# A change to a kernel

A Trainium2 kernel in raw Bass for eight cores. Each change is traced through the code before it is run; then its result is given, and at the end why.

## The inputs

From the reference program:

~~~python
D_MODEL = 1024
BATCH = 8
SEQ = 8192
DEPTH = 1
DEC_BATCH = 32
DEC_SEQ = 2048
PAST_LEN = 128
MIX_WIDTH = D_MODEL
W_A = MIX_WIDTH // 2
W_B = MIX_WIDTH - W_A
HEAD_DIM = 64
N_HEADS_A = W_A // HEAD_DIM
N_HEADS_B = W_B // HEAD_DIM
CONV_A = 3
CONV_B = 31
RMS_EPS = 1e-6
LN_EPS = 1e-5
IN_COLS = 4 * W_A + 3 * W_B
SPLITS = (W_A, 2 * W_A, 3 * W_A, 4 * W_A, 4 * W_A + W_B, 4 * W_A + 2 * W_B)
kernel_name = "hybrid_gated_conv_conformer_encoder"
def setup_inputs(seed: int = 0) -> dict:
    key = jax.random.key(seed)
    ks = jax.random.split(key, 16)
    f32 = jnp.float32
    D = D_MODEL
    x_prompt = jax.random.normal(ks[0], (BATCH, SEQ, D), f32)
    x_sample = jax.random.normal(ks[1], (DEC_BATCH, DEC_SEQ, D), f32)
    c_prompt = jax.random.normal(ks[2], (BATCH, D), f32)
    c_sample = jax.random.normal(ks[3], (DEC_BATCH, D), f32)
    norm_g = 1.0 + 0.02 * jax.random.normal(ks[4], (DEPTH, D), f32)
    w_ada = jax.random.normal(ks[5], (DEPTH, D, 3 * D), f32) * (D ** -0.5)
    b_ada = 0.02 * jax.random.normal(ks[6], (DEPTH, 3 * D), f32)
    w_in = jax.random.normal(ks[7], (DEPTH, D, IN_COLS), f32) * (D ** -0.5)
    conv_a_w = jax.random.normal(ks[8], (DEPTH, CONV_A, W_A), f32) * (CONV_A ** -0.5)
    conv_b_w = jax.random.normal(ks[9], (DEPTH, CONV_B, W_B), f32) * (CONV_B ** -0.5)
    conv_b_b = 0.02 * jax.random.normal(ks[10], (DEPTH, W_B), f32)
    ln_g = 1.0 + 0.02 * jax.random.normal(ks[11], (DEPTH, W_B), f32)
    ln_b = 0.02 * jax.random.normal(ks[12], (DEPTH, W_B), f32)
    w_out = jax.random.normal(ks[13], (DEPTH, MIX_WIDTH, D), f32) * (MIX_WIDTH ** -0.5)
    final_g = 1.0 + 0.02 * jax.random.normal(ks[14], (D,), f32)
    return {"x_prompt": x_prompt, "x_sample": x_sample, "c_prompt": c_prompt, "c_sample": c_sample,
            "norm_g": norm_g, "w_ada": w_ada, "b_ada": b_ada, "w_in": w_in,
            "conv_a_w": conv_a_w, "conv_b_w": conv_b_w, "conv_b_b": conv_b_b,
            "ln_g": ln_g, "ln_b": ln_b, "w_out": w_out, "final_g": final_g}
~~~

## The kernel

This version passes the check below. Parts that the changes do not touch are left out, as marked.

~~~python
import contextlib
import numpy as np
import concourse.bass as bass
import concourse.mybir as mybir
from concourse.bass_utils import run_bass_kernel_spmd
F32 = mybir.dt.float32
BF16 = mybir.dt.bfloat16
AF = mybir.ActivationFunctionType
ALU = mybir.AluOpType
D = 1024
NT = 512
# ... lines 12 to 26 stand in the diff
    tile_seq, tile_first, tile_last = [], [], []
    for s, cnt in enumerate(seq_tiles):
# ... lines 29 to 33 left out
    x_d = nc.dram_tensor("x", [n * NT, D], F32, kind="ExternalInput").ap()
    cT_d = nc.dram_tensor("cT", [D, nseq], F32, kind="ExternalInput").ap()
    ng_d = nc.dram_tensor("ngT", [128, 8], F32, kind="ExternalInput").ap()
    wada_d = nc.dram_tensor("w_ada", [D, 3 * D], F32, kind="ExternalInput").ap()
# ... lines 38 to 49 stand in the diff
    gate_d = nc.dram_tensor("gate_scratch", [nseq, D], F32).ap()
    with contextlib.ExitStack() as st:
        def sb(name, shape, dt):
            return st.enter_context(nc.sbuf_tensor(name, shape, dt))
        def ps(name, shape, dt):
            return st.enter_context(nc.psum_tensor(name, shape, dt))
        def sem(name):
# ... lines 57 to 63 stand in the diff
        gsT = sb("gsT", [128, 8, nseq], F32)
        shT = sb("shT", [128, 8, nseq], F32)
        fg_bc = sb("fg_bc", [128, D], F32)
        hraw = sb("hraw", [128, 8, NT], BF16)
        xs = [sb("xs%d" % i, [128, D], BF16) for i in range(2)]
# ... lines 69 to 82 stand in the diff
        CB0, RB0 = pb[4:8], pb[0:4]
# ... lines 84 to 104 stand in the diff
        rsA = vec[:, 58:62]
        ssE = vec[:, 62:70]
        msE = vec[:, 70:78]
# ... lines 108 to 123 left out
        hTv = hT[:].rearrange("p k n -> p (k n)").bitcast(F32)
        xtv = xt[:].rearrange("p k n -> p (k n)").bitcast(F32)
        x4 = xt[:].rearrange("p k n -> p (k n)").rearrange("p (q n) -> p q n", q=4)
        xblk = xt[:].rearrange("p (k a) n -> p k a n", a=4)
# ... lines 128 to 140 stand in the diff
        s_sa, s_ms, s_ra, s_xs = sem("a_square"), sem("a_ms"), sem("a_rs"), sem("xs_made")
        s_xt, s_hr = sem("blocks_turned"), sem("hraw_moved")
        s_tp, s_hT = sem("pe_transposed"), sem("hT_made")
# ... lines 144 to 155 stand in the diff
                order += [("a", 0, q) for q in range(4)] + [("a", 1, q) for q in range(4) if n > 1]
            elif i < n - 1:
# ... lines 158 to 162 left out
        for m, (kind, i, q) in enumerate(order):
# ... lines 164 to 180 left out
        def tensor_program(pe):
# ... lines 182 to 186 left out
            def transposes(kc, bank, half=0):
                pt = bank[:].bitcast(BF16)[:, half * NT:half * NT + NT]
# ... lines 189 to 191 left out
            def block0(name, banks, done):
                blk = mm_blocks[name]
# ... lines 194 to 209 left out
            def out_group(d, g):
                bank = out_bank(d, g)
                sub, h = g // 2, g % 2
                for kc in range(8):
                    if g == 0 and kc < 4:
                        pe.wait_ge(s_ca, 4 * d + kc + 1)
                    elif g == 0:
                        pe.wait_ge(s_yb, 4 * d + kc - 3)
# ... lines 218 to 233 stand in the diff
                pe.matmul(CB[j][:], lhsT=Bn[:], rhs=zq[j], start=False, stop=True, skip_group_check=True).then_inc(s_ct, 1)
            def var(c, j):
# ... lines 236 to 252 stand in the diff
                    pe.wait_ge(s_gs, 1)
                if kc == 7:
                    pe.wait_ge(s_cbs, 1)
# ... lines 256 to 273 left out
            for i in range(1, n + 2):
                cur, c, d = i < n, i - 1, i - 2
                if cur:
# ... lines 277 to 316 left out
                    for j in range(4):
# ... lines 318 to 324 left out
                        else:
# ... lines 326 to 334 stand in the diff
                        pe.wait_ge(s_sz, 4 * i + 4)
# ... lines 336 to 389 left out
        def scalar_program(act):
            def a_square(i, q):
                b, k = slot_of[("a", i, q)]
                act.wait_ge(s_xl[b], 16 * (k + 1))
# ... lines 394 to 400 stand in the diff
                    act.wait_ge(s_sa, 4 * i)
                act.activation(out=sq_junk[q % 2], in_=xb[b][:], func=AF.Square, accum_out=ssA[:, q:q + 1]).then_inc(s_sa, 1)
            def ln_out(c, j):
                act.wait_ge(s_nm, 4 * c + (3, 4, 3, 4)[j])
                if c == 0 and j == 0:
# ... lines 406 to 413 stand in the diff
                    src = (hTv, xtv)[q // 2][:, (q % 2) * D:(q % 2 + 1) * D]
                else:
                    src = xb[slot_of[("d", d, q)][0]][:]
# ... lines 417 to 421 left out
            def z_copy(c, j):
# ... lines 423 to 429 left out
                elif j == 2:
                    act.wait_ge(s_gst, 64)
                    act.wait_ge(s_wcd, 2)
                    act.wait_ge(s_wcp, 2)
# ... lines 434 to 446 stand in the diff
                act.activation(out=TR[j % 2][:], in_=vbank[:], func=AF.Ln, bias=LN_EPS, scale=1.0).then_inc(s_ln, 1)
                act.wait_ge(s_ln, 4 * c + j + 1)
                act.activation(out=TR[j % 2][:], in_=TR[j % 2][:], func=AF.Exp, scale=-0.5).then_inc(s_rs, 1)
            def pre_table(func, col):
                act.activation(out=dmy[:, col:col + 1], in_=ones[:, 0:1], func=func)
            act.wait_ge(s_ld["cT"], 16)
            act.activation(out=thc, in_=cT_sb, func=AF.Tanh, scale=0.5).then_inc(s_th0, 1)
# ... lines 454 to 456 left out
            for i in range(n + 2):
                cur, c, d = i < n, i - 1, i - 2
# ... lines 459 to 520 left out
        def vector_program(dve):
            def ms_a(i):
                dve.wait_ge(s_sa, 4 * i + 4)
# ... lines 524 to 557 stand in the diff
                    if c == 0:
# ... lines 559 to 576 stand in the diff
                return xb[slot_of[("d", d, q)][0]][:]
            def add(d, g):
# ... lines 579 to 614 left out
            def modulate_bank(i, kc, bank, half=0):
                s = tile_seq[i]
                dve.wait_ge(s_tp, kc + 1 if i == 0 else 8 * i + 2 * (kc // 2) + 2)
                dve.tensor_scalar(out=hT[:, kc, :], in0=bank[:].bitcast(BF16)[:, half * NT:half * NT + NT], scalar1=gsT[:, kc, s:s + 1], scalar2=shT[:, kc, s:s + 1],
                                  op0=ALU.mult, op1=ALU.add).then_inc(s_hT, 1)
            dve.wait_ge(s_th0, 1)
            dve.scalar_tensor_tensor(out=thc, in0=thc, scalar=1.0, in1=cT_sb, op0=ALU.add, op1=ALU.mult).then_inc(s_sct0, 1)
# ... lines 622 to 627 stand in the diff
            dve.wait_ge(s_modt, 1)
            dve.wait_ge(s_ld["badaT"], 16)
            btv = CB0[1][:].rearrange("p (c t h s) -> p t h c s", c=4, t=2, h=2)
            for h in range(2):
                dve.tensor_tensor(out=shT[:, 4 * h:4 * h + 4, :], in0=btv[:, 0, h, :, 0:nseq],
                                  in1=badaT[:, 0, 4 * h:4 * h + 4].unsqueeze(2).to_broadcast([128, 4, nseq]), op=ALU.add)
                dve.scalar_tensor_tensor(out=gsT[:, 4 * h:4 * h + 4, :], in0=btv[:, 1, h, :, 0:nseq], scalar=1.0,
                                         in1=badaT[:, 1, 4 * h:4 * h + 4].unsqueeze(2).to_broadcast([128, 4, nseq]),
                                         op0=ALU.add, op1=ALU.add).then_inc(s_gs0, 1)
            dve.wait_ge(s_gs0, 2)
# ... lines 638 to 644 stand in the diff
            for i in range(n + 2):
                cur, c, d = i < n, i - 1, i - 2
                for j in range(4):
                    if cur:
# ... lines 649 to 659 stand in the diff
                            fin_scale(d - 1, 2)
                        elif j == 1:
                            fin_ms(d - 1, 3)
                        elif j == 2:
                            fin_scale(d - 1, 3)
# ... lines 665 to 681 stand in the diff
                        dve.wait_ge(s_ai, 4 * i + j + 1)
                        if j == 0 and i == 1:
                            dve.wait_ge(s_wcp, 2)
# ... lines 685 to 696 stand in the diff
                        for g in range(4):
                            dve.tensor_tensor(out=gsb[32 * g:32 * g + nseq, 0:256], in0=RB[0][32 * g:32 * g + nseq, 0:256],
                                              in1=bgate[32 * g:32 * g + nseq, :], op=ALU.add).then_inc(s_gg, 1)
# ... lines 700 to 774 left out
        def gpsimd_program(pool):
            made = [0]
            def const(op):
                made[0] += 1
                op.then_inc(s_const, 1)
            def again():
                pool.wait_ge(s_const, made[0])
            def mk_ident(t):
# ... lines 783 to 798 stand in the diff
                                   in_=win_d[k2 * 256:(k2 + 1) * 256, blk * NT:(blk + 1) * NT].rearrange("(k p) n -> p k n", p=128)).then_inc(s_wi[blk][k2], 16)
            def rs_a(i):
# ... lines 801 to 809 left out
                for q in range(4):
# ... lines 811 to 815 left out
                    if q == 2 and i - 2 in folds:
# ... lines 817 to 825 stand in the diff
                pool.tensor_tensor(out=rsE[:, e:e + 1], in0=msE[:, e:e + 1], in1=mhalf[:, 0:1], op=ALU.pow).then_inc(s_re, 1)
            def product(i, kc):
                pool.wait_ge(s_fl[kc], 16 * (fold_no[i] + 1))
                pool.tensor_tensor(out=w_out_sb[:, kc, :], in0=stage_of(kc, i), in1=gate_bc, op=ALU.mult).then_inc(s_wo, 1)
# ... lines 830 to 842 stand in the diff
            const(pool.memset(mhalf, -0.5))
            again()
# ... lines 845 to 849 left out
            for i in range(n + 2):
                cur, c, d = i < n, i - 1, i - 2
# ... lines 852 to 865 left out
                    product(i - 1, 6)
# ... lines 867 to 875 stand in the diff
                    product(i - 1, 7)
# ... lines 877 to 885 left out
        def sync_program(sp):
            def small(t, dram, key):
                sp.dma_start(out=t, in_=dram).then_inc(s_ld[key], 16)
            def x_load(kind, i, q):
# ... lines 890 to 907 stand in the diff
                if i >= 3:
                    sp.wait_ge(s_hT, 8 * i)
                sp.wait_ge(s_xt, 4 * (i - 1))
                for r in range(4):
                    for a in range(4):
# ... lines 913 to 924 stand in the diff
                buf = wst[m % 4]
                if m < 8:
                    sp.dma_start(out=buf, in_=wada_d[m * 128:(m + 1) * 128, 0:2 * D]).then_inc(s_wa[m % 4], 16)
                else:
                    sp.dma_start(out=buf.rearrange("p (k n) -> p k n", k=2),
                                 in_=wada_d[(m - 8) * 256:(m - 7) * 256, 2 * D:3 * D].rearrange("(k p) n -> p k n", p=128)).then_inc(s_wa[m % 4], 16)
            def fold_load(i, kc):
                sp.dma_start(out=stage_of(kc, i), in_=wout_d[kc * 128:(kc + 1) * 128, :]).then_inc(s_fl[kc], 16)
# ... lines 933 to 935 left out
            for q in range(4):
# ... lines 937 to 946 stand in the diff
                w_ada_load(m)
            for i in range(n + 2):
                cur, c, d = i < n, i - 1, i - 2
# ... lines 950 to 955 stand in the diff
                    x_load("a", i + 1, 3)
                if i - 1 in folds:
                    if d - 1 >= 0:
                        sp.wait_ge(s_dd, 8 * d)
                    fold_load(i - 1, 5)
# ... lines 961 to 968 stand in the diff
                    sp.wait_ge(s_wi[2][3], 16)
# ... lines 970 to 972 left out
                    sp.wait_ge(s_wi[3][3], 16)
# ... lines 974 to 987 left out
                if i == n:
                    sp.wait_ge(s_mb, 4 * n)
# ... lines 990 to 996 stand in the diff
                    if i + 1 < n:
                        sp.wait_ge(s_hT, 8 * (i + 2))
                    sp.dma_start(out=gate_bc, in_=gate_d[folds[i]:folds[i] + 1, :].partition_broadcast(128)).then_inc(s_gl, 16)
                    sp.wait_ge(s_cv, 4 * i)
                    for kc in range(5):
# ... lines 1002 to 1007 stand in the diff
            y_store(n - 1, 2)
            y_store(n - 1, 3)
            for b in range(XBN):
                cnt = sum(1 for m, k in enumerate(order) if k[0] == "d" and m % XBN == b)
                if cnt:
                    sp.wait_ge(s_yst[b], 16 * cnt)
# ... lines 1014 to 1032 left out
def _core_inputs(k, x_prompt, x_sample, c_prompt, c_sample, shared):
    xs4 = x_sample[4 * k:4 * k + 4].reshape(-1, D)
    x = np.concatenate([x_prompt[k], xs4], axis=0)
    cT = np.ascontiguousarray(np.concatenate([c_prompt[k][None], c_sample[4 * k:4 * k + 4]], axis=0).T)
    m = {"x": np.ascontiguousarray(x, dtype=np.float32), "cT": cT.astype(np.float32)}
# ... lines 1038 to 1050 stand in the diff
        "ngT": f(np.asarray(norm_g)[0].reshape(8, 128).T),
# ... lines 1052 to 1064 stand in the diff
def kernel(x_prompt, x_sample, c_prompt, c_sample, norm_g, w_ada, b_ada, w_in,
           conv_a_w, conv_b_w, conv_b_b, ln_g, ln_b, w_out, final_g):
    x_prompt = np.asarray(x_prompt, dtype=np.float32)
# ... lines 1068 to 1081 left out
~~~

## The check

Each version is built for the chip and then run in the instruction-level simulator with its race detector on. The run must end, and the outputs must be finite and agree with the reference within bounds. A version can fail by a data race, a semaphore race, a deadlock, NaN or inf, wrong values, a read of memory that it has not written, or a refusal by the build. The simulator fills memory that was never written with NaN and refuses most reads of bytes that still belong to an earlier tile.

## Change 1, to the kernel above

~~~diff
--- before.py
+++ after.py
@@ -12,15 +12,16 @@
 INC = 3584
 KB = 31
 KA = 3
-NQ = 8
-UW = NT + 32
-XW = NT + 4 * (NQ - 1)
+NQ = 4
+NH = NT // 2
+HW = 8
+XW = NH + 4 * (NQ - 1)
 RMS_EPS = 1e-6
 LN_EPS = 1e-5
 N_CORES = 8
 SEQ_TILES = (16, 4, 4, 4, 4)
 XBN = 5
-N_CONST = 23
+N_CONST = 13
 def build_nc(seq_tiles=SEQ_TILES):
     nseq = len(seq_tiles)
     n = sum(seq_tiles)
@@ -38,12 +39,11 @@
     bada_d = nc.dram_tensor("b_ada", [1, 3 * D], F32, kind="ExternalInput").ap()
     badaT_d = nc.dram_tensor("badaT", [128, 16], F32, kind="ExternalInput").ap()
     win_d = nc.dram_tensor("w_in", [D, INC], F32, kind="ExternalInput").ap()
-    cbk_d = nc.dram_tensor("cbk", [128, 12], F32, kind="ExternalInput").ap()
     ca_d = nc.dram_tensor("caT", [128, 4 * KA], F32, kind="ExternalInput").ap()
-    wsel_d = nc.dram_tensor("wsel", [128, 4 * 4 * NQ], F32, kind="ExternalInput").ap()
-    cbb_d = nc.dram_tensor("cbbT", [128, 4], F32, kind="ExternalInput").ap()
-    lng_d = nc.dram_tensor("lngT", [128, 4], F32, kind="ExternalInput").ap()
-    lnb_d = nc.dram_tensor("lnbT", [128, 4], F32, kind="ExternalInput").ap()
+    wsel_d = nc.dram_tensor("wsel", [128, 4 * 8 * NQ * 2], F32, kind="ExternalInput").ap()
+    cbb_d = nc.dram_tensor("cbbT", [128, 8], F32, kind="ExternalInput").ap()
+    lng_d = nc.dram_tensor("lngT", [128, 8], F32, kind="ExternalInput").ap()
+    lnb_d = nc.dram_tensor("lnbT", [128, 8], F32, kind="ExternalInput").ap()
     wout_d = nc.dram_tensor("w_out", [D, D], F32, kind="ExternalInput").ap()
     fg_d = nc.dram_tensor("fg", [1, D], F32, kind="ExternalInput").ap()
     y_d = nc.dram_tensor("y", [n * NT, D], F32, kind="ExternalOutput").ap()
@@ -57,7 +57,7 @@
             return st.enter_context(nc.semaphore(name))
         w_in_sb = sb("w_in_sb", [128, 8, INC], BF16)
         w_out_sb = sb("w_out_sb", [128, 8, D], BF16)
-        WC = sb("WC", [128, 4, 4, NQ, 32], BF16)
+        WC = sb("WC", [128, 4, 8, NQ, 32], BF16)
         Bm = sb("Bm", [128, 128], BF16)
         Bn = sb("Bn", [128, 128], BF16)
         ident = sb("ident", [128, 128], BF16)
@@ -69,14 +69,15 @@
         xt = sb("xt", [128, 32, 128], BF16)
         hT = sb("hT", [128, 8, NT], BF16)
         yT = [sb("yT%d" % i, [128, 8, NT], BF16) for i in range(3)]
-        u_sb = [sb("u%d" % i, [128, 4, UW], BF16) for i in range(2)]
-        X = sb("X", [128, 4, 4, XW], BF16)
+        u_sb = [sb("u%d" % i, [128, 4, 2, NH + 2 * HW], BF16) for i in range(2)]
+        X = sb("X", [128, 8, 4, XW], BF16)
         t1_sb = [sb("t1%d" % i, [128, 4, NT + 2], BF16) for i in range(2)]
         sqb = [sb("sq%d" % i, [128, NT], BF16) for i in range(3)]
         xb = [sb("xb%d" % i, [128, D], F32) for i in range(XBN)]
         TA = [sb("TA%d" % i, [128, NT], F32) for i in range(2)]
         TC = sb("TC", [128, NT], F32)
         TR = [sb("TR%d" % i, [128, NT], F32) for i in range(2)]
+        ZS = [sb("ZS%d" % i, [128, NT], F32) for i in range(2)]
         vec = sb("vec", [128, 86], F32)
         pb = [ps("pb%d" % i, [128, NT], F32) for i in range(8)]
         CB, RB = pb[0:4], pb[4:8]
@@ -84,21 +85,21 @@
         zq = [t[:] for t in sqb] + [xs[1][:, 0:NT]]
         bgate = sqb[0][:].bitcast(F32)
         scT = sqb[1][:].bitcast(F32).rearrange("p (k s) -> p k s", k=8)
-        wsel = sqb[2][:].bitcast(F32)[:, 0:16 * NQ].rearrange("p (j g q) -> p j g q", j=4, g=4)
+        wsel = sqb[2][:].bitcast(F32).rearrange("p (j a f) -> p j a f", j=4, f=2)
         t1f = t1_sb[1][:].rearrange("p j n -> p (j n)").bitcast(F32)
         identf, Cm = t1f[:, 0:128], t1f[:, 128:256]
         cT_sb = t1f[:, 256:256 + 8 * nseq].rearrange("p (k s) -> p k s", k=8)
         thc = t1f[:, 320:320 + 8 * nseq].rearrange("p (k s) -> p k s", k=8)
-        dg, ngT, cbb = t1f[:, 400:432], t1f[:, 432:440], t1f[:, 456:460]
+        dg, ngT, cbb = t1f[:, 400:416], t1f[:, 432:440], t1f[:, 456:464]
+        par = t1f[0:2, 464:592]
         badaT = t1f[:, 440:456].rearrange("p (t k) -> p t k", t=2)
         mod_sb, gsb = TC, sqb[2][:].bitcast(F32)
         ones = vec[:, 0:8]
         mhalf = vec[:, 8:12]
         caT = vec[:, 12:24]
-        cbk = vec[:, 24:36]
-        lng = vec[:, 36:40]
-        lnb = vec[:, 40:44]
-        cbs = vec[:, 44:48]
+        lng = vec[:, 24:32]
+        lnb = vec[:, 32:40]
+        cbs = vec[:, 40:48]
         dmy = vec[:, 48:50]
         ssA = vec[:, 50:54]
         msA = vec[:, 54:58]
@@ -128,13 +129,13 @@
         sq_junk = [t[:].bitcast(BF16) for t in TR]
         s_const, s_cst2 = sem("const_made"), sem("const_late")
         s_th0, s_sct0, s_sct, s_sctz = sem("tanh_c"), sem("silu_c_half"), sem("silu_c"), sem("silu_c_zero")
-        s_ld = {k: sem("ld_" + k) for k in ("cT", "ngT", "badaT", "wsel", "cbb", "caT", "cbk", "lng", "lnb", "fg")}
+        s_ld = {k: sem("ld_" + k) for k in ("cT", "ngT", "badaT", "wsel", "cbb", "caT", "lng", "lnb", "fg")}
         s_wa = [sem("w_ada%d" % i) for i in range(4)]
         s_ldb = sem("b_gate")
         s_wi = [[sem("w_in%d_%d" % (b, k)) for k in range(4)] for b in range(7)]
         s_mod, s_modc, s_modt, s_gs0, s_gs, s_gt, s_gg, s_gst = (sem("mod_mm"), sem("mod_copy"), sem("mod_tr"), sem("gs_part"), sem("gs_made"),
                                                                 sem("gate_mm"), sem("gate_add"), sem("gate_stored"))
-        s_cbm, s_cbs, s_cbk, s_wcd, s_wcp = sem("cb_mm"), sem("cbs_made"), sem("cbk_half"), sem("wc_dve"), sem("wc_pool")
+        s_par, s_bm, s_cbm, s_cbs, s_wcd, s_wcp = sem("parity_mm"), sem("means_made"), sem("cb_mm"), sem("cbs_made"), sem("wc_dve"), sem("wc_pool")
         s_xl = [sem("x_loaded%d" % b) for b in range(XBN)]
         s_yst = [sem("y_stored%d" % b) for b in range(XBN)]
         s_xll, s_ysl = [sem("xlast%d" % i) for i in range(4)], [sem("ylast%d" % i) for i in range(4)]
@@ -144,12 +145,14 @@
         s_mg, s_mv, s_ma, s_mc, s_mzb, s_mza, s_mb = (sem("mm_g"), sem("mm_v"), sem("mm_a"), sem("mm_c"), sem("mm_zb"), sem("mm_za"), sem("mm_b"))
         s_th, s_ai, s_gb, s_sz = sem("tanh_g"), sem("a_copied"), sem("gb_made"), sem("silu_za")
         s_u, s_uh, s_t1, s_t1h, s_ga = sem("u_made"), sem("u_halo"), sem("t1_made"), sem("t1_halo"), sem("ga_made")
-        s_xf, s_cl0, s_cl = sem("X_filled"), sem("conv_tail_part"), sem("conv_tail")
+        s_xf, s_zm = sem("X_filled"), [sem("z_moved0"), sem("z_moved1")]
         s_cap, s_ca = sem("conv_a_part"), sem("yA_made")
         s_cv, s_zc, s_ct, s_sq, s_vr, s_ln, s_rs, s_nm, s_so, s_yb = (sem("conv_done"), sem("z_copied"), sem("centred"), sem("squared"), sem("var_done"),
                                                                      sem("ln_var"), sem("rstd"), sem("normed"), sem("silu_z"), sem("yB_made"))
         s_dd, s_ad, s_sf, s_me, s_re, s_fs = sem("out_mm"), sem("res_added"), sem("y_squared"), sem("y_ms"), sem("y_rs"), sem("y_scaled")
         s_gl, s_fl, s_wo = sem("gate_bc"), [sem("wout_stage%d" % k) for k in range(8)], sem("w_out_made")
+        def tile_rows(dram, i, q):
+            return dram[i * NT:(i + 1) * NT, :].rearrange("(h p f) d -> f h p d", h=2, f=2)[q // 2, q % 2]
         order = []
         for i in range(n + 2):
             if i == 0:
@@ -218,16 +221,14 @@
                     m = pe.matmul(bank[:], lhsT=yT[d % 3][:, kc, sub * 128:(sub + 1) * 128], rhs=w_out_sb[:, kc, h * NT:(h + 1) * NT],
                                   start=(kc == 0), stop=(kc == 7))
                 m.then_inc(s_dd, 1)
-            def conv(c, j, begun):
-                nq = NQ - 1 if begun else NQ
-                if begun:
-                    pe.wait_ge(s_cl, 4 * c + j + 1)
-                else:
+            def conv(c, j):
+                if c >= 1:
                     pe.wait_ge(s_so, 4 * (c - 1) + j + 1)
-                for q in range(nq):
-                    for g in range(4):
-                        m = pe.matmul(CB[j][32 * g:32 * g + 32, :], lhsT=WC[:, j, g, q, :], rhs=X[:, j, g, 4 * q:4 * q + NT],
-                                      start=(q == 0 and not begun), stop=(q == nq - 1), tile_position=(0, 32 * g), skip_group_check=begun)
+                for h in range(2):
+                    for q in range(NQ):
+                        for k in range(4):
+                            m = pe.matmul(CB[j][32 * k:32 * k + 32, h * NH:(h + 1) * NH], lhsT=WC[:, j, 4 * h + k, q, :], rhs=X[:, 4 * h + k, j, 4 * q:4 * q + NH],
+                                          start=(q == 0 and h == 0), stop=(q == NQ - 1), tile_position=(0, 32 * k), skip_group_check=True)
                 m.then_inc(s_cv, 1)
             def centre(c, j):
                 pe.wait_ge(s_zc, 4 * c + j + 1)
@@ -236,17 +237,19 @@
                 bank = var_bank(c, j)
                 pe.wait_ge(s_sq, 4 * c + j + 1)
                 pe.matmul(bank[:], lhsT=Bm[:], rhs=zq[j], start=True, stop=True).then_inc(s_vr, 1)
+            pe.wait_ge(s_const, N_CONST)
+            pe.matmul(CB0[2][:, 0:128], lhsT=par, rhs=par, start=True, stop=True).then_inc(s_par, 1)
             pe.wait_ge(s_sct, 1)
             for kc in range(8):
                 pe.wait_ge(s_wa[kc % 4], 16 * (kc // 4 + 1))
                 strips(CB0[0], kc, lambda g, kc=kc: wst[kc % 4][:, g * NT:(g + 1) * NT], NT, s_mod)
-            pe.wait_ge(s_const, N_CONST)
             pe.wait_ge(s_modc, 1)
             for k in range(4):
                 m = pe.transpose(out=CB0[1][:, k * 128:(k + 1) * 128], in_=mod_sb[:, k * 128:(k + 1) * 128], identity=identf)
             m.then_inc(s_modt, 1)
             pe.wait_ge(s_ld["cbb"], 16)
-            pe.matmul(CB0[2][:, 0:4], lhsT=Cm, rhs=cbb, start=True, stop=True).then_inc(s_cbm, 1)
+            pe.wait_ge(s_bm, 3)
+            pe.matmul(CB0[2][:, 128:136], lhsT=Cm, rhs=cbb, start=True, stop=True).then_inc(s_cbm, 1)
             pe.wait_ge(s_xs, 4)
             for kc in range(8):
                 if kc == 6:
@@ -326,9 +329,9 @@
                             pe.wait_ge(s_ga, 4 * i + j - 1)
                         group("b", i, j, RB[(2 * j + 1) % 4], s_mb)
                 if c < n:
-                    pe.wait_ge(s_xf, 256 * (c + 1))
-                    for j in range(4):
-                        conv(c, j, cur)
+                    pe.wait_ge(s_xf, 128 * (c + 1))
+                    for j in range(4):
+                        conv(c, j)
                     centre(c, 0)
                     centre(c, 1)
                     if cur:
@@ -394,7 +397,7 @@
                 if i >= 1:
                     act.wait_ge(s_ms, i)
                 if i >= 3:
-                    act.wait_ge(s_yb, 4 * (i - 3) + 3 + q % 2)
+                    act.wait_ge(s_zm[q % 2], 128 * (i - 2))
                 if q >= 2:
                     act.wait_ge(s_sa, 4 * i + q - 1)
                 elif i >= 1:
@@ -406,8 +409,11 @@
                     act.wait_ge(s_ld["lng"], 16)
                     act.wait_ge(s_ld["lnb"], 16)
                 if j >= 2:
-                    act.wait_ge(s_yb, 4 * c + j - 1)
-                act.activation(out=TR[j % 2][:], in_=CB[j][:], func=AF.Silu, scale=lng[:, j:j + 1], bias=lnb[:, j:j + 1]).then_inc(s_so, 1)
+                    act.wait_ge(s_zm[j % 2], 64 * (2 * c + 1))
+                for h in range(2):
+                    hs = slice(h * NH, (h + 1) * NH)
+                    m = act.activation(out=TR[j % 2][:, hs], in_=CB[j][:, hs], func=AF.Silu, scale=lng[:, 2 * j + h:2 * j + h + 1], bias=lnb[:, 2 * j + h:2 * j + h + 1])
+                m.then_inc(s_so, 1)
             def fin_square(d, q):
                 act.wait_ge(s_ad, 8 * d + 2 * q + 2)
                 if d == n - 1:
@@ -434,13 +440,16 @@
                 act.activation(out=zq[j], in_=CB[j][:], func=AF.Copy).then_inc(s_zc, 1)
             def square(c, j):
                 act.wait_ge(s_ct, 4 * c + j + 1)
-                act.activation(out=zq[j], in_=CB[j][:], func=AF.Square, bias=cbs[:, j:j + 1], scale=1.0).then_inc(s_sq, 1)
+                for h in range(2):
+                    hs = slice(h * NH, (h + 1) * NH)
+                    m = act.activation(out=zq[j][:, hs], in_=CB[j][:, hs], func=AF.Square, bias=cbs[:, 2 * j + h:2 * j + h + 1], scale=1.0)
+                m.then_inc(s_sq, 1)
             def rstd(c, j):
                 act.wait_ge(s_vr, 4 * c + j + 1)
                 if j >= 2:
                     act.wait_ge(s_nm, 4 * c + j - 1)
                 elif c >= 1:
-                    act.wait_ge(s_yb, 4 * (c - 1) + j + 3)
+                    act.wait_ge(s_zm[j % 2], 128 * c)
                 if j < 2:
                     act.wait_ge(s_sa, 4 * min(c + 3, n))
                 vbank = var_bank(c, j)
@@ -524,34 +533,31 @@
                 if i >= 1:
                     dve.wait_ge(s_ra, i)
                 dve.tensor_scalar(out=msA, in0=ssA, scalar1=1.0 / D, scalar2=RMS_EPS, op0=ALU.mult, op1=ALU.add).then_inc(s_ms, 1)
-            def halo(i, bufs, w, made, done):
-                cur_, prv = bufs[i % 2], bufs[1 - i % 2]
-                dve.wait_ge(made, 4 * i + 4)
+            def u_halo(i):
+                cu, pu = u_sb[i % 2], u_sb[1 - i % 2]
+                dve.wait_ge(s_u, 4 * i + 4)
                 if tile_first[i]:
-                    m = dve.memset(cur_[:, :, 0:w], 0.0)
+                    m = dve.memset(cu[:, :, :, 0:HW], 0.0)
                 else:
-                    dve.tensor_copy(out=prv[:, :, NT + w:NT + 2 * w], in_=cur_[:, :, w:2 * w])
-                    m = dve.tensor_copy(out=cur_[:, :, 0:w], in_=prv[:, :, NT:NT + w])
+                    dve.tensor_copy(out=pu[:, :, :, NH + HW:NH + 2 * HW], in_=cu[:, :, :, HW:2 * HW])
+                    m = dve.tensor_copy(out=cu[:, :, :, 0:HW], in_=pu[:, :, :, NH:NH + HW])
                 if tile_last[i]:
-                    m = dve.memset(cur_[:, :, NT + w:NT + 2 * w], 0.0)
-                m.then_inc(done, 1)
-            def conv_tail(c, j):
-                u = u_sb[c % 2]
-                if j == 0:
-                    dve.wait_ge(s_uh, c + 2)
-                if c >= 1:
-                    dve.wait_ge(s_so, 4 * (c - 1) + j + 1)
-                elif j == 0:
-                    dve.wait_ge(s_cbk, 1)
-                dve.tensor_scalar(out=CB[j][:], in0=u[:, j, 28:28 + NT], scalar1=cbk[:, 3 * j:3 * j + 1], scalar2=None, op0=ALU.mult).then_inc(s_cl0, 1)
-                dve.wait_ge(s_cl0, 8 * c + 2 * j + 1)
-                dve.scalar_tensor_tensor(out=CB[j][:], in0=u[:, j, 29:29 + NT], scalar=cbk[:, 3 * j + 1:3 * j + 2], in1=CB[j][:],
-                                         op0=ALU.mult, op1=ALU.add).then_inc(s_cl0, 1)
-                dve.wait_ge(s_cl0, 8 * c + 2 * j + 2)
-                dve.scalar_tensor_tensor(out=CB[j][:], in0=u[:, j, 30:30 + NT], scalar=cbk[:, 3 * j + 2:3 * j + 3], in1=CB[j][:],
-                                         op0=ALU.mult, op1=ALU.add).then_inc(s_cl, 1)
+                    m = dve.memset(cu[:, :, :, NH + HW:NH + 2 * HW], 0.0)
+                m.then_inc(s_uh, 1)
+            def t1_halo(i):
+                ct, pt = t1_sb[i % 2], t1_sb[1 - i % 2]
+                dve.wait_ge(s_t1, 4 * i + 4)
+                if tile_first[i]:
+                    m = dve.memset(ct[:, :, 0:1], 0.0)
+                else:
+                    dve.tensor_copy(out=pt[:, :, NT + 1:NT + 2], in_=ct[:, :, NH + 1:NH + 2])
+                    m = dve.tensor_copy(out=ct[:, :, 0:1], in_=pt[:, :, NH:NH + 1])
+                if tile_last[i]:
+                    m = dve.memset(ct[:, :, NT + 1:NT + 2], 0.0)
+                m.then_inc(s_t1h, 1)
             def conv_a(c, j):
-                t1 = t1_sb[c % 2]
+                t1 = t1_sb[c % 2][:, j, :].rearrange("p (f m) -> p f m", f=2)
+                acc = TC[:].rearrange("p (f m) -> p f m", f=2)
                 w = lambda k: caT[:, j * KA + k:j * KA + k + 1]
                 if j == 0:
                     dve.wait_ge(s_t1h, min(c + 2, n))
@@ -559,18 +565,22 @@
                         dve.wait_ge(s_ld["caT"], 16)
                 if 4 * c + j >= 1:
                     dve.wait_ge(s_ca, 4 * c + j)
-                dve.tensor_scalar(out=TC[:], in0=t1[:, j, 0:NT], scalar1=w(0), scalar2=None, op0=ALU.mult).then_inc(s_cap, 1)
+                dve.tensor_scalar(out=acc[:, 0, :], in0=t1[:, 1, 0:NH], scalar1=w(1), scalar2=None, op0=ALU.mult)
+                dve.tensor_scalar(out=acc[:, 1, :], in0=t1[:, 0, 1:NH + 1], scalar1=w(1), scalar2=None, op0=ALU.mult).then_inc(s_cap, 1)
                 dve.wait_ge(s_cap, 12 * c + 3 * j + 1)
-                dve.scalar_tensor_tensor(out=TC[:], in0=t1[:, j, 1:1 + NT], scalar=w(1), in1=TC[:], op0=ALU.mult, op1=ALU.add).then_inc(s_cap, 1)
+                dve.scalar_tensor_tensor(out=acc, in0=t1[:, :, 0:NH], scalar=w(0), in1=acc, op0=ALU.mult, op1=ALU.add).then_inc(s_cap, 1)
                 dve.wait_ge(s_cap, 12 * c + 3 * j + 2)
-                dve.scalar_tensor_tensor(out=TC[:], in0=t1[:, j, 2:2 + NT], scalar=w(2), in1=TC[:], op0=ALU.mult, op1=ALU.add).then_inc(s_cap, 1)
+                dve.scalar_tensor_tensor(out=acc, in0=t1[:, :, 1:NH + 1], scalar=w(2), in1=acc, op0=ALU.mult, op1=ALU.add).then_inc(s_cap, 1)
                 dve.wait_ge(s_cap, 12 * c + 3 * j + 3)
                 dve.wait_ge(s_ga, 4 * c + j + 1)
                 dve.tensor_tensor(out=yT[c % 3][:, j, :], in0=TC[:], in1=yT[c % 3][:, j, :], op=ALU.mult).then_inc(s_ca, 1)
             def norm(c, j):
                 dve.wait_ge(s_rs, 4 * c + j + 1)
-                dve.scalar_tensor_tensor(out=CB[j][:], in0=CB[j][:], scalar=cbs[:, j:j + 1], in1=TR[j % 2][:],
-                                         op0=ALU.add, op1=ALU.mult).then_inc(s_nm, 1)
+                for h in range(2):
+                    hs = slice(h * NH, (h + 1) * NH)
+                    m = dve.scalar_tensor_tensor(out=CB[j][:, hs], in0=CB[j][:, hs], scalar=cbs[:, 2 * j + h:2 * j + h + 1], in1=TR[j % 2][:, hs],
+                                                 op0=ALU.add, op1=ALU.mult)
+                m.then_inc(s_nm, 1)
             def rows(d, q):
                 if d == n - 1:
                     return (hTv, xtv)[q // 2][:, (q % 2) * D:(q % 2 + 1) * D]
@@ -622,6 +632,10 @@
             dve.wait_ge(s_sct0, 1)
             dve.wait_ge(s_sctz, 1)
             dve.tensor_scalar(out=scT[:, :, 0:nseq], in0=thc, scalar1=0.5, scalar2=None, op0=ALU.mult).then_inc(s_sct, 1)
+            dve.wait_ge(s_par, 1)
+            dve.tensor_scalar(out=Bm[:], in0=CB0[2][:, 0:128], scalar1=1.0 / 64, scalar2=None, op0=ALU.mult).then_inc(s_bm, 1)
+            dve.tensor_scalar(out=Bn[:], in0=CB0[2][:, 0:128], scalar1=-1.0 / 64, scalar2=None, op0=ALU.mult).then_inc(s_bm, 1)
+            dve.scalar_tensor_tensor(out=Cm, in0=CB0[2][:, 0:128], scalar=-1.0 / 64, in1=identf, op0=ALU.mult, op1=ALU.add).then_inc(s_bm, 1)
             ms_a(0)
             dve.wait_ge(s_mod, 8)
             dve.tensor_copy(out=mod_sb[:], in_=CB0[0][:]).then_inc(s_modc, 1)
@@ -638,7 +652,7 @@
             dve.wait_ge(s_ld["ngT"], 16)
             dve.tensor_tensor(out=gsT[:], in0=gsT[:], in1=ngT.unsqueeze(2).to_broadcast([128, 8, nseq]), op=ALU.mult).then_inc(s_gs, 1)
             dve.wait_ge(s_cbm, 1)
-            dve.tensor_copy(out=cbs, in_=CB0[2][:, 0:4]).then_inc(s_cbs, 1)
+            dve.tensor_copy(out=cbs, in_=CB0[2][:, 128:136]).then_inc(s_cbs, 1)
             dve.wait_ge(s_gs, 1)
             for kc in range(8):
                 modulate_bank(0, kc, pb[(kc + 7) % 8])
@@ -649,11 +663,12 @@
                         dve.wait_ge(s_mv, 4 * i + j + 1)
                         dve.wait_ge(s_th, 4 * i + j + 1)
                         if i >= 2:
-                            dve.wait_ge(s_xf, 256 * (i - 1))
+                            dve.wait_ge(s_xf, 128 * (i - 1))
                         elif j == 0:
                             dve.wait_ge(s_const, N_CONST)
                         vbank = CB0[j] if i == 0 else RB[(2 * j + 1) % 4]
-                        dve.scalar_tensor_tensor(out=u_sb[i % 2][:, j, 15:15 + NT], in0=TA[j % 2][:], scalar=1.0, in1=vbank[:],
+                        dve.scalar_tensor_tensor(out=u_sb[i % 2][:, j, :, HW:HW + NH], in0=TA[j % 2][:].rearrange("p (f m) -> p f m", f=2), scalar=1.0,
+                                                 in1=vbank[:].rearrange("p (f m) -> p f m", f=2),
                                                  op0=ALU.add, op1=ALU.mult).then_inc(s_u, 1)
                     if d >= 1:
                         if j == 0:
@@ -665,17 +680,15 @@
                     if j == 1 and 0 <= d < n - 1 and d not in whole_a:
                         conv_a(d, 2)
                 if cur:
-                    halo(i, u_sb, 15, s_u, s_uh)
+                    u_halo(i)
                 if 0 <= d < n - 1 and d not in whole_a:
                     conv_a(d, 3)
                 if i == 0:
-                    dve.wait_ge(s_ld["cbk"], 16)
                     dve.wait_ge(s_ld["wsel"], 16)
-                    dve.tensor_scalar(out=cbk, in0=cbk, scalar1=0.5, scalar2=None, op0=ALU.mult).then_inc(s_cbk, 1)
                     for j in (0, 2):
-                        dve.tensor_tensor(out=WC[:, j].rearrange("p g q c -> p (g q) c"),
-                                          in0=wsel[:, j].rearrange("p g q -> p (g q)").unsqueeze(2).to_broadcast([128, 4 * NQ, 32]),
-                                          in1=dg.unsqueeze(1).to_broadcast([128, 4 * NQ, 32]), op=ALU.mult).then_inc(s_wcd, 1)
+                        dve.tensor_tensor(out=WC[:, j].rearrange("p g q (c f) -> p (g q) c f", f=2),
+                                          in0=wsel[:, j].unsqueeze(2).to_broadcast([128, 8 * NQ, 16, 2]),
+                                          in1=dg.unsqueeze(1).unsqueeze(3).to_broadcast([128, 8 * NQ, 16, 2]), op=ALU.mult).then_inc(s_wcd, 1)
                 if cur:
                     for j in range(4):
                         dve.wait_ge(s_mc, 4 * i + j + 1)
@@ -685,12 +698,12 @@
                         elif j == 0 and i >= 2:
                             dve.wait_ge(s_cap, 12 * (i - 1))
                         cbank = CB0[j] if i == 0 else RB[(2 * j + 1) % 4]
-                        dve.tensor_tensor(out=t1_sb[i % 2][:, j, 1:1 + NT], in0=cbank[:], in1=TA[j % 2][:], op=ALU.mult).then_inc(s_t1, 1)
+                        dve.tensor_tensor(out=t1_sb[i % 2][:, j, NH + 1:NT + 1], in0=cbank[:, 0:NH], in1=TA[j % 2][:, 0:NH], op=ALU.mult)
+                        dve.tensor_tensor(out=t1_sb[i % 2][:, j, 1:NH + 1], in0=cbank[:, NH:NT], in1=TA[j % 2][:, NH:NT], op=ALU.mult).then_inc(s_t1, 1)
                         if i >= 1:
                             if j == 2 and i < n - 1:
                                 ms_a(i + 1)
-                            conv_tail(c, j)
-                    halo(i, t1_sb, 1, s_t1, s_t1h)
+                    t1_halo(i)
                     if i == 1:
                         dve.wait_ge(s_gt, 8)
                         dve.wait_ge(s_ldb, 64)
@@ -783,16 +796,6 @@
                 const(pool.memset(t, 0.0))
                 again()
                 const(pool.affine_select(out=t, in_=t, compare_op=ALU.not_equal, fill=1.0, base=0, pattern=[[-1, 128]], channel_multiplier=1))
-            def mk_block(t, val, diag=None):
-                const(pool.memset(t, val))
-                again()
-                const(pool.affine_select(out=t[:, 0:64], in_=t[:, 0:64], compare_op=ALU.is_ge, fill=0.0, base=63,
-                                         pattern=[[0, 64]], channel_multiplier=-1))
-                const(pool.affine_select(out=t[:, 64:128], in_=t[:, 64:128], compare_op=ALU.is_ge, fill=0.0, base=-64,
-                                         pattern=[[0, 64]], channel_multiplier=1))
-                if diag is not None:
-                    again()
-                    const(pool.affine_select(out=t, in_=t, compare_op=ALU.not_equal, fill=diag, base=0, pattern=[[-1, 128]], channel_multiplier=1))
             def load_w_in(blk):
                 for k2 in range(4):
                     pool.dma_start(out=w_in_sb[:, 2 * k2:2 * k2 + 2, blk * NT:(blk + 1) * NT],
@@ -817,9 +820,9 @@
                         product(i - 2, 7)
                     pool.tensor_scalar(out=x4[:, q, :] if i < 2 else xs[q % 2][:], in0=xb[b][:], scalar1=rsA[:, q:q + 1], scalar2=1.0, op0=ALU.mult, op1=ALU.mult).then_inc(s_xs, 1)
             def y_b(c, j):
-                pool.wait_ge(s_so, 4 * c + j + 1)
+                pool.wait_ge(s_zm[j % 2], 64 * (2 * c + j // 2 + 1))
                 pool.wait_ge(s_gb, 4 * c + j + 1)
-                pool.tensor_tensor(out=yT[c % 3][:, 4 + j, :], in0=TR[j % 2][:], in1=yT[c % 3][:, 4 + j, :], op=ALU.mult).then_inc(s_yb, 1)
+                pool.tensor_tensor(out=yT[c % 3][:, 4 + j, :], in0=ZS[j % 2][:], in1=yT[c % 3][:, 4 + j, :], op=ALU.mult).then_inc(s_yb, 1)
             def fin_rs(d, q):
                 e = (4 * d + q) % 8
                 pool.wait_ge(s_me, 4 * d + q + 1)
@@ -830,13 +833,15 @@
             pool.memset(scT, 0.0).then_inc(s_sctz, 1)
             mk_ident(ident[:])
             mk_ident(identf)
-            mk_block(Cm, -1.0 / 64, diag=63.0 / 64)
-            mk_block(Bm[:], 1.0 / 64)
-            mk_block(Bn[:], -1.0 / 64)
-            const(pool.memset(dg, 0.0))
-            for k4 in range(4):
-                again()
-                const(pool.affine_select(out=dg, in_=dg, compare_op=ALU.not_equal, fill=0.5, base=-32 * k4, pattern=[[-1, 32]], channel_multiplier=1))
+            const(pool.memset(par, 0.0))
+            again()
+            const(pool.affine_select(out=par.rearrange("p (a f) -> p a f", f=2), in_=par.rearrange("p (a f) -> p a f", f=2), compare_op=ALU.not_equal,
+                                     fill=1.0, base=0, pattern=[[0, 64], [-1, 2]], channel_multiplier=1))
+            const(pool.memset(dg, 0.5))
+            again()
+            const(pool.affine_select(out=dg, in_=dg, compare_op=ALU.is_ge, fill=0.0, base=0, pattern=[[-8, 16]], channel_multiplier=1))
+            again()
+            const(pool.affine_select(out=dg, in_=dg, compare_op=ALU.is_ge, fill=0.0, base=7, pattern=[[8, 16]], channel_multiplier=-1))
             for t in u_sb:
                 const(pool.memset(t[:], 0.0))
             const(pool.memset(ones, 1.0))
@@ -867,9 +872,9 @@
                 if i == 0:
                     pool.wait_ge(s_ld["wsel"], 16)
                     for j in (1, 3):
-                        pool.tensor_tensor(out=WC[:, j].rearrange("p g q c -> p (g q) c"),
-                                           in0=wsel[:, j].rearrange("p g q -> p (g q)").unsqueeze(2).to_broadcast([128, 4 * NQ, 32]),
-                                           in1=dg.unsqueeze(1).to_broadcast([128, 4 * NQ, 32]), op=ALU.mult).then_inc(s_wcp, 1)
+                        pool.tensor_tensor(out=WC[:, j].rearrange("p g q (c f) -> p (g q) c f", f=2),
+                                          in0=wsel[:, j].unsqueeze(2).to_broadcast([128, 8 * NQ, 16, 2]),
+                                          in1=dg.unsqueeze(1).unsqueeze(3).to_broadcast([128, 8 * NQ, 16, 2]), op=ALU.mult).then_inc(s_wcp, 1)
                 if i + 1 < n:
                     rs_a(i + 1)
                 elif i - 1 in folds:
@@ -890,18 +895,23 @@
                 b, k = slot_of[(kind, i, q)]
                 if (kind, i, q) in freed:
                     sp.wait_ge(*freed[(kind, i, q)])
-                r = i * NT + q * 128
-                sp.dma_start(out=xb[b][:], in_=x_d[r:r + 128, :]).then_inc(s_xl[b], 16)
+                sp.dma_start(out=xb[b][:], in_=tile_rows(x_d, i, q)).then_inc(s_xl[b], 16)
             def x_fill(c):
                 sp.wait_ge(s_uh, min(c + 2, n))
                 if c >= 1:
                     sp.wait_ge(s_cv, 4 * c)
                 if c in folds:
                     sp.wait_ge(s_wo, 8 * fold_no[c] + 5)
-                u = u_sb[c % 2]
-                for g in range(4):
-                    for k4 in range(4):
-                        sp.dma_start(out=X[32 * k4:32 * k4 + 32, :, g, :], in_=u[32 * g:32 * g + 32, :, k4:k4 + XW]).then_inc(s_xf, 16)
+                for k in range(8):
+                    f, o = (0, (k + 1) // 2) if k % 2 else (1, k // 2)
+                    sp.dma_start(out=X[k::8], in_=u_sb[c % 2][:, :, f, o:o + XW]).then_inc(s_xf, 16)
+            def z_moves(c, j):
+                sp.wait_ge(s_so, 4 * c + j + 1)
+                if 4 * c + j >= 2:
+                    sp.wait_ge(s_yb, 4 * c + j - 1)
+                for h in range(2):
+                    for f in range(2):
+                        sp.dma_start(out=ZS[j % 2][64 * h:64 * h + 64, f * NH:(f + 1) * NH], in_=TR[j % 2][f::2, h * NH:(h + 1) * NH]).then_inc(s_zm[j % 2], 16)
             def move_blocks(i):
                 if i - 2 in folds:
                     sp.wait_ge(s_wo, 8 * (fold_no[i - 2] + 1))
@@ -913,12 +923,11 @@
                         sp.dma_start(out=hraw[32 * a:32 * a + 32, :, 128 * r:128 * r + 128], in_=xblk[32 * r:32 * r + 32, :, a, :]).then_inc(s_hr, 16)
             def y_store(d, q):
                 sp.wait_ge(s_fs, 4 * d + q + 1)
-                r = d * NT + q * 128
                 if d == n - 1:
-                    sp.dma_start(out=y_d[r:r + 128, :], in_=(hTv, xtv)[q // 2][:, (q % 2) * D:(q % 2 + 1) * D]).then_inc(s_ysl[q], 16)
+                    sp.dma_start(out=tile_rows(y_d, d, q), in_=(hTv, xtv)[q // 2][:, (q % 2) * D:(q % 2 + 1) * D]).then_inc(s_ysl[q], 16)
                 else:
                     b, k = slot_of[("d", d, q)]
-                    sp.dma_start(out=y_d[r:r + 128, :], in_=xb[b][:]).then_inc(s_yst[b], 16)
+                    sp.dma_start(out=tile_rows(y_d, d, q), in_=xb[b][:]).then_inc(s_yst[b], 16)
             def w_ada_load(m):
                 if m >= 4:
                     sp.wait_ge(s_mod, min(m - 3, 8))
@@ -937,10 +946,9 @@
                 x_load("a", 0, q)
             small(ngT, ng_d, "ngT")
             small(badaT, badaT_d.rearrange("p (t k) -> p t k", t=2), "badaT")
-            small(wsel, wsel_d.rearrange("p (j g q) -> p j g q", j=4, g=4), "wsel")
+            small(wsel, wsel_d.rearrange("p (j a f) -> p j a f", j=4, f=2), "wsel")
             small(cbb, cbb_d, "cbb")
             small(caT, ca_d, "caT")
-            small(cbk, cbk_d, "cbk")
             small(lng, lng_d, "lng")
             small(lnb, lnb_d, "lnb")
             for m in range(4, 8):
@@ -950,6 +958,8 @@
                 if 1 <= i < n - 1:
                     for q in range(3):
                         x_load("a", i + 1, q)
+                if 2 <= i <= n:
+                    z_moves(i - 2, 0)
                 if d >= 1:
                     y_store(d - 1, 2)
                 if 1 <= i < n - 1:
@@ -961,8 +971,13 @@
                     fold_load(i - 1, 6)
                     sp.wait_ge(s_wo, 8 * fold_no[i - 1] + 1)
                     fold_load(i - 1, 7)
+                if 2 <= i <= n:
+                    z_moves(i - 2, 1)
+                    z_moves(i - 2, 2)
                 if d >= 1:
                     y_store(d - 1, 3)
+                if 2 <= i <= n:
+                    z_moves(i - 2, 3)
                 if 1 <= i < n:
                     x_fill(i - 1)
                 if i == 0:
@@ -990,7 +1005,7 @@
                     sp.wait_ge(s_hr, 256 * (n - 2))
                     for q in range(4):
                         sp.dma_start(out=(hTv, xtv)[q // 2][:, (q % 2) * D:(q % 2 + 1) * D],
-                                     in_=x_d[(n - 1) * NT + q * 128:(n - 1) * NT + (q + 1) * 128, :]).then_inc(s_xll[q], 16)
+                                     in_=tile_rows(x_d, n - 1, q)).then_inc(s_xll[q], 16)
                 if i in folds:
                     if i == 1:
                         sp.wait_ge(s_gst, 64)
@@ -1002,6 +1017,9 @@
                         fold_load(i, kc)
                 if i == n - 1:
                     x_fill(i)
+                if i == n:
+                    for j in range(4):
+                        z_moves(n - 1, j)
                 if d >= 0:
                     y_store(d, 0)
                     y_store(d, 1)
@@ -1038,13 +1056,23 @@
     m.update(shared)
     return m
 def _wsel(w):
-    out = np.zeros((4, 32, 4, 4, NQ), np.float32)
-    wk = w.reshape(KB, 4, 4, 32)
+    out = np.zeros((16, 8, 4, 8, NQ, 2), np.float32)
+    wk = w.reshape(KB, 4, 8, 16)
     for q in range(NQ):
-        for k4 in range(4):
-            if 4 * q + k4 < KB:
-                out[k4, :, :, :, q] = wk[4 * q + k4].transpose(2, 0, 1)
-    return np.ascontiguousarray(out.reshape(128, 4 * 4 * NQ))
+        for s in range(8):
+            for f in range(2):
+                if 0 <= 8 * q + s - f < KB:
+                    out[:, s, :, :, q, f] = wk[8 * q + s - f].transpose(2, 0, 1)
+    return np.ascontiguousarray(out.reshape(128, 4 * 8 * NQ * 2))
+def _phase_rows(v):
+    r = np.asarray(v, dtype=np.float32).reshape(4, 2, 4, 16).transpose(2, 3, 0, 1)
+    return np.repeat(r.reshape(64, 8), 2, axis=0)
+def _w_in(w):
+    w = np.array(w, dtype=np.float32)
+    for blk in (4, 5):
+        cols = w[:, blk * NT:(blk + 1) * NT].reshape(D, 4, 8, 16)
+        w[:, blk * NT:(blk + 1) * NT] = cols.transpose(0, 1, 3, 2).reshape(D, NT)
+    return w
 def _shared(norm_g, w_ada, b_ada, w_in, conv_a_w, conv_b_w, conv_b_b, ln_g, ln_b, w_out, final_g):
     f = lambda a: np.ascontiguousarray(np.asarray(a, dtype=np.float32))
     return {
@@ -1052,13 +1080,12 @@
         "w_ada": f(np.asarray(w_ada)[0]),
         "b_ada": f(np.asarray(b_ada)[0].reshape(1, 3 * D)),
         "badaT": f(np.asarray(b_ada)[0][:2 * D].reshape(16, 128).T),
-        "w_in": f(np.asarray(w_in)[0]),
+        "w_in": f(_w_in(np.asarray(w_in)[0])),
         "caT": f(np.asarray(conv_a_w)[0].reshape(KA, 4, 128).transpose(2, 1, 0).reshape(128, 4 * KA)),
         "wsel": _wsel(np.asarray(conv_b_w, dtype=np.float32)[0]),
-        "cbk": f(np.asarray(conv_b_w)[0][28:31].reshape(3, 4, 128).transpose(2, 1, 0).reshape(128, 12)),
-        "cbbT": f(np.asarray(conv_b_b)[0].reshape(4, 128).T),
-        "lngT": f(np.asarray(ln_g)[0].reshape(4, 128).T),
-        "lnbT": f(np.asarray(ln_b)[0].reshape(4, 128).T),
+        "cbbT": f(_phase_rows(np.asarray(conv_b_b)[0])),
+        "lngT": f(_phase_rows(np.asarray(ln_g)[0])),
+        "lnbT": f(_phase_rows(np.asarray(ln_b)[0])),
         "w_out": f(np.asarray(w_out)[0]),
         "fg": f(np.asarray(final_g).reshape(1, D)),
     }
~~~

### Trace

1. The diff in order.
 - Constants: NQ=4, NH=256, HW=8, XW=268, N_CONST=13.
 - Inputs: cbk goes; wsel is 256 wide; cbb, lng, lnb have 8 columns.
 - SBUF: WC, u_sb and X are reshaped; ZS is new; the view par is new, dg narrows, and cbs, lng, lnb move.
 - Semaphores: s_cl, s_cl0, s_cbk go; s_par, s_bm, s_zm[2] come.
 - DRAM: tile_rows picks even or odd rows.
 - PE: conv loses the DVE head start; a parity matmul goes to CB0[2].
 - ACT: ln_out and square are split by half; waits move from s_yb to s_zm.
 - DVE: u_halo, t1_halo, conv_a, norm, means, WC and t1 are rewritten.
 - Pool: the constants change, and y_b reads ZS.
 - SP: x_fill has 8 DMAs per tile; z_moves is new.
 - Host: _wsel, _phase_rows, _w_in.

2. Space. Printed tensors per partition: w_in 57344, w_out 16384, WC 8192, Bm/Bn/ident 768, gsT/shT 320, fg 4096, hraw 8192, xs 4096, xt 8192, hT 8192, yT 24576, u 8704, X 17152, t1 8224, sqb 3072, xb 20480, TA 4096, TC 2048, TR 4096, ZS 4096, vec 344. The sum is 212664. The Trainium skill's SBUF page gives 224−16, about 208 KiB usable. It fits by about 170 bytes; padding vec and both t1 buffers to 32 bytes adds only 40. Lines 108 to 123 are left out, so an allocation there is not visible.

3. Constants. Two identities give 4, par 2, dg 3, u 2, ones 1, mhalf 1: 13, as N_CONST says. dg keeps 0.5 where 8c <= p <= 8c+7. par[f,p] is 1 where p%2==f, so par.T@par is the same-parity matrix. Each row has 64 members, so 1/64 is right. t1f has 1028 floats; par ends at 592 and meets neither cbb (456:464) nor thc (ends 360).

4. Could startup form a cycle? PE waits s_const, then emits s_par; DVE gives s_sct before waiting s_par; PE then needs s_sct. Pool's printed constants wait only on s_const. No cycle. Cm needs identf, ordered through PE's constant wait. `pe.wait_ge(s_bm, 3)` comes before PE writes CB0[2] again, so DVE's reads of that bank have ended.

5. Time layout. In tile_rows, q gives f=q//2, h=q%2, so columns are f*256+m for time 2m+f. Stores use the same map.

6. Convolution. _w_in puts channel 16g+cc on partition 8cc+g. X[k::8] is [16,8,4,268], and the source is [128,4,268]. Flattened in order, X[8cc+k,g,j,x] = u[8cc+g,j,f,o+x]. For k odd (f=0, o=(k+1)/2) and k even (f=1, o=k/2) the time is 2x+k−15 either way. The matmul reads x=4q+m, and output 2m+f needs tap 8q+k−f, exactly _wsel's index. Last trip: q=3, k=7, f=1 is tap 30; f=0 would be 31 and has weight zero. The highest source index is 4+267=271, written by the right halo 264:272. So no NaN enters.

7. Is the DMA with differing shapes legal? Element counts agree: 137216 each. Partitions move by dim 0 only on both sides, as the SBUF page requires for operands. The Trainium skill does not say whether the builder insists on equal shapes; this stays a risk.

8. PSUM flags. `start=(q == 0 and h == 0)` per quadrant. By the PSUM page the first clears the 2 KiB bank's bits in that quadrant, so h=1, q=0 finds clear bits in columns 256:512 and overwrites. Later q add, and centre adds over all 512. A start at h=1 would have erased h=0's bits; there is none.

9. WC operands: out [128,32,16,2], wsel [128,32,1→16,2], dg [128,1→32,16,1→2]. Three free dimensions match the three-dimensional tensor_tensor layout. Column 2c+f lands on partition 32k+2cc+f. _phase_rows repeats (k,cc) over f with column 2j+h, matching norm, square and ln_out.

10. Removed s_cl: what orders WC before conv(0,1)? DVE's WC precedes u_halo(1), which gives s_uh=2 for x_fill(0), for which PE waits through s_xf. Pool's j=1,3 were covered by DVE's s_wcp wait ahead of conv_tail. PE still runs `pe.wait_ge(s_ga, 4 * i + j - 1)`: at i=1, j=3 it needs 6, so ga(1,1). That product reads PSUM and is presumably DVE work after the t1 loop, where DVE has passed s_wcp. The defining line is left out, but the path is plausible.

11. Does conv(0,j) now meet an unfinished reader of pb[0:4]? PE has waited s_sz at 8 (ACT through tile 1), s_ga, and s_xf (DVE past u_halo(1)). Tile 0's readers lie earlier on those in-order engines. For c>=1, `pe.wait_ge(s_so, ...)` stands.

12. conv_a. t1 viewed [2,257]: row 0 is odd(−1), odd(0..255); row 1 is even(0..255), even(256). Even output: w0·row0[m], w1·row1[m], w2·row0[m+1]. Odd: w0·row1[m], w1·row0[m+1], w2·row1[m+1]. Both are right. The halo copies index 257 to 513 and 256 to 0. s_cap still rises 3 per j, and the un-signalled first write precedes the signalled one on the in-order DVE.

13. u_halo copies 8 per phase from NH:NH+8 (m=248..255). u rewrites wait 128*(i−1), which is x_fill(i−2) at 8×16 each. X rewrites wait s_cv 4c.

14. z_moves. ZS[64h+16k+cc, f*256+m] = TR[32k+2cc+f, h*256+m], natural channel order. Each call adds 64. For c=0: y_b(0,0) waits 64, y_b(0,2) waits 128, y_b(1,0) waits 192. Can the next call's increments fill an earlier wait? z_moves(c,2) waits s_so for ln_out(c,2), itself behind s_zm, and s_yb 4c+1. z_moves(c+1,0) waits s_yb 4c+3. The next-tile ACT waits precede their own ln_out. No premature passing.

15. TR reuse: rstd(c,0) waits 128c, a_square(i) waits 128(i−2), ln_out(c,2) waits 64(2c+1); all cover the DMA reading. ZS reuse waits for y_b two back.

16. Deadlock on SP. z_moves(i−2,3) sits behind y_store(i−3,3), which needs DVE's u loop at j=2. PE's out(i−2) needs s_ca 4d+4, which outside whole_a comes after the u loop, so PE has passed those groups. rstd(i−2) needs a_square(i), whose loads SP issued one trip earlier. x_fill(i−1) after the moves matches conv(i−1) needing s_so of i−2. The order of fin_rs, y_b and early product calls on Pool is left out; `sp.wait_ge(s_wo, 8 * fold_no[i - 1] + 1)` ahead of z_moves(i−2,1) could cycle if Pool put y_b(i−2,1) first. No printed line shows that. At i=n the four last moves precede only output stores.

17. Weighing. The arithmetic and semaphore counts hold. Riskiest is y_b reading ZS, closed by `pool.wait_ge(s_zm[j % 2], ...)`; what remains is the unseen Pool order, the reshaping DMA and the tight space. The forecast is a pass, with deadlock the likeliest alternative.

Verdict before the run: it passes the check (chance of passing: 70 in 100).

### Result

The version passed the check. It also gave the right result on a Trainium2 chip.

## Why change 1 passed

A near version failed with a semaphore race:

~~~text
SemaphoreRace: Activation (I-16182) waits for semaphore $205 z_moved >= 64, which can be met by SP (I-27082) (incremented it to 16), SP (I-27083) (incremented it to 32), SP (I-27084) (incremented it to 48), SP (I-27085) (incremented it to 64) and also by SP (I-27093) (incremented it to 80), SP (I-27094) (incremented it to 96), SP (I-27095) (incremented it to 112), SP (I-27096) (incremented it to 128): on hardware the wait may pass after either.
~~~

From that version to this one (the hunks that bear on the fault; 2 others are left out):

~~~diff
--- before.py
+++ after.py
@@ -146,5 +146,5 @@
         s_th, s_ai, s_gb, s_sz = sem("tanh_g"), sem("a_copied"), sem("gb_made"), sem("silu_za")
         s_u, s_uh, s_t1, s_t1h, s_ga = sem("u_made"), sem("u_halo"), sem("t1_made"), sem("t1_halo"), sem("ga_made")
-        s_xf, s_zm = sem("X_filled"), sem("z_moved")
+        s_xf, s_zm = sem("X_filled"), [sem("z_moved0"), sem("z_moved1")]
         s_cap, s_ca = sem("conv_a_part"), sem("yA_made")
         s_cv, s_zc, s_ct, s_sq, s_vr, s_ln, s_rs, s_nm, s_so, s_yb = (sem("conv_done"), sem("z_copied"), sem("centred"), sem("squared"), sem("var_done"),
@@ -410,5 +410,5 @@
                     act.wait_ge(s_ld["lnb"], 16)
                 if j >= 2:
-                    act.wait_ge(s_zm, 64 * (4 * c + j - 1))
+                    act.wait_ge(s_zm[j % 2], 64 * (2 * c + 1))
                 for h in range(2):
                     hs = slice(h * NH, (h + 1) * NH)
@@ -821,5 +821,5 @@
                     pool.tensor_scalar(out=x4[:, q, :] if i < 2 else xs[q % 2][:], in0=xb[b][:], scalar1=rsA[:, q:q + 1], scalar2=1.0, op0=ALU.mult, op1=ALU.mult).then_inc(s_xs, 1)
             def y_b(c, j):
-                pool.wait_ge(s_zm, 64 * (4 * c + j + 1))
+                pool.wait_ge(s_zm[j % 2], 64 * (2 * c + j // 2 + 1))
                 pool.wait_ge(s_gb, 4 * c + j + 1)
                 pool.tensor_tensor(out=yT[c % 3][:, 4 + j, :], in0=ZS[j % 2][:], in1=yT[c % 3][:, 4 + j, :], op=ALU.mult).then_inc(s_yb, 1)
@@ -912,5 +912,5 @@
                 for h in range(2):
                     for f in range(2):
-                        sp.dma_start(out=ZS[j % 2][64 * h:64 * h + 64, f * NH:(f + 1) * NH], in_=TR[j % 2][f::2, h * NH:(h + 1) * NH]).then_inc(s_zm, 16)
+                        sp.dma_start(out=ZS[j % 2][64 * h:64 * h + 64, f * NH:(f + 1) * NH], in_=TR[j % 2][f::2, h * NH:(h + 1) * NH]).then_inc(s_zm[j % 2], 16)
             def move_blocks(i):
                 if i - 2 in folds:
~~~

The easiest place to break was the count on `s_zm`. `z_moves(0, 0)` and `z_moves(0, 1)` can be in flight together: each waits only for its own `ln_out`, and the `s_yb` guard starts at `4 * c + j >= 2`. Each call adds 4 x 16 = 64.

The near version used one semaphore. In `ln_out(0, 2)` the old wait was `64 * (4 * c + j - 1)`, which is 64. The message's Activation wait for `z_moved >= 64` is therefore likely this one. SP's first four increments (16 to 64) are the j = 0 moves and the next four (80 to 128) likely the j = 1 moves, so either set could meet it, and with increments of the j = 1 moves in the count the wait could pass while the TR slot was still being read.

The rule behind the message: a wait that counts DMA increments races with a DMA increment that it did not count when that increment is ordered neither after the wait nor after the increments that it counted. The Trainium skill's DMA page advises one semaphore per in-flight slot.

`s_zm` as a list, incremented as `s_zm[j % 2]`, gives each slot its own count. The next call on one slot cannot start early: `z_moves(c, 2)` waits for `ln_out(c, 2)`, which waits for `64 * (2 * c + 1)`, and for `y_b(c, 0)` through `s_yb`. `z_moves(c + 1, 0)` waits for `y_b(c, 2)` in the same way.

The trace in hindsight. The forecast was right. Step 14 decided it: it asked whether a later call's increments could fill an earlier wait and closed that with `s_so`, `s_zm` and `s_yb`. It treated calls on one slot, and did not spell out that j = 0 and j = 1 run unordered. Step 11 is false in one point: the printed `pe.wait_ge(s_sz, 4 * i + 4)` stands after the `conv` calls and `centre(c, 1)`, so PE has not passed it when `conv(0, j)` starts; of the waits that step names, only those on `s_ga` and `s_xf` are printed ahead of `conv`. The run shows that its conclusion held all the same. The result settles step 7's doubt about the DMA with differing shapes and step 2's doubt about space, where about 170 bytes were left before padding. It also ends the cycle feared in step 16. Steps 10 and 16 rested in part on left-out lines: where `s_ga` is incremented and the order of the Pool calls.

To carry over. When DMA moves alternate between two buffers, check for each wait that every call that raises its semaphore and that it does not count is ordered after the wait or after the increments that it counted.
